# A change to a kernel

A Trainium2 kernel in raw Bass for eight cores. Each change is traced through the code before it is run; then its result is given, and at the end why.

## The inputs

From the reference program:

~~~python
D_MODEL = 1024
BATCH = 8
SEQ = 4096
DEPTH = 1
EPS = 1e-6
D_FF = 2816
CONV_CH = D_MODEL
CONV_WIDTH = 31
HEAD_DIM = 64
N_Q_HEADS = 16
N_KV_HEADS = 4
GROUP = N_Q_HEADS // N_KV_HEADS
WINDOW = 128
BLOCK = WINDOW
N_BUCKETS = 32
MAX_DISTANCE = 128
Q_W = N_Q_HEADS * HEAD_DIM
KV_W = N_KV_HEADS * HEAD_DIM
SPLITS = (2 * CONV_CH, Q_W, KV_W, KV_W, D_MODEL, D_MODEL)
IN_W = sum(SPLITS)
kernel_name = "hybrid_conformer_conv_swa_sink_macaron"
def setup_inputs(seed: int = 0) -> dict:
    key = jax.random.key(seed)
    ks = jax.random.split(key, 24)
    f32 = jnp.float32
    def w(k, shape, fan_in):
        return jax.random.normal(k, shape, f32) * (fan_in ** -0.5)
    def gain(k, n):
        return jnp.ones((n,), f32) + 0.01 * jax.random.normal(k, (n,), f32)
    return {
        "x": jax.random.normal(ks[0], (BATCH, SEQ, D_MODEL), f32),
        "ffn1_norm": gain(ks[1], D_MODEL),
        "ffn1_w_in": w(ks[2], (D_MODEL, 2 * D_FF), D_MODEL),
        "ffn1_w_out": w(ks[3], (D_FF, D_MODEL), D_FF),
        "mix_norm": gain(ks[4], D_MODEL),
        "w_in": w(ks[5], (D_MODEL, IN_W), D_MODEL),
        "conv_dw_kernel": w(ks[6], (CONV_WIDTH, CONV_CH), CONV_WIDTH),
        "conv_dw_bias": 0.01 * jax.random.normal(ks[7], (CONV_CH,), f32),
        "conv_ln_g": gain(ks[8], CONV_CH),
        "conv_ln_b": 0.01 * jax.random.normal(ks[9], (CONV_CH,), f32),
        "conv_w_proj": w(ks[10], (CONV_CH, D_MODEL), CONV_CH),
        "q_norm": gain(ks[11], HEAD_DIM),
        "k_norm": gain(ks[12], HEAD_DIM),
        "attn_sinks": jax.random.normal(ks[13], (N_Q_HEADS,), f32),
        "rel_bias": 0.1 * jax.random.normal(ks[14], (N_BUCKETS, N_Q_HEADS), f32),
        "attn_w_o": w(ks[15], (Q_W, D_MODEL), Q_W),
        "w_out": w(ks[16], (D_MODEL, D_MODEL), D_MODEL),
        "ffn2_norm": gain(ks[17], D_MODEL),
        "ffn2_w_in": w(ks[18], (D_MODEL, 2 * D_FF), D_MODEL),
        "ffn2_w_out": w(ks[19], (D_FF, D_MODEL), D_FF),
    }
~~~

## The kernel

This version passes the check below. Parts that the changes do not touch are left out, as marked.

~~~python
import math
from contextlib import ExitStack
import numpy as np
import concourse.bass as bass
import concourse.mybir as mybir
from concourse.bass_utils import run_bass_kernel_spmd
F32 = mybir.dt.float32
BF16 = mybir.dt.bfloat16
AF = mybir.ActivationFunctionType
ALU = mybir.AluOpType
S = 4096
D = 1024
DFF = 2816
FC = DFF // 128
KC = D // 128
EPS = 1e-6
CW = 31
T = 512
NT = S // T
QS = [(0, 6), (6, 12), (12, 17), (17, 22)]
NSLOT = 11
GRAN = 64
KB = 1024
ENGS = ["pe", "act", "dve", "pool", "sp"]
DMA_GBPS = 0.25e6
DMA_BOTH = 0.16e6
MARGIN = {"sp": 0.5, "pool": 2.0}
TABLE = {AF.Silu: "silu", AF.Tanh: "silu", AF.Exp: "nl", AF.Ln: "nl"}
class View:
    def __init__(self, get, toks, pt=None):
        self.get = get
        self.toks = toks
        self.pt = pt
    @property
    def ap(self):
        return self.get()
class Buf:
    def __init__(self, nc, name, off, shape, dtype):
        self.size = 4 if dtype == F32 else 2
        self.shape = tuple(shape)
        self.off = off
        self.t = nc.alloc_sbuf_tensor_at(name, [128] + list(shape), dtype, offset=off)
        self.idx = np.arange(int(np.prod(shape))).reshape(self.shape)
        self.cache = {}
    def v(self, *ix, p=None, f=None):
        key = str(ix)
        if key not in self.cache:
            el = self.idx[ix].ravel() * self.size + self.off
            self.cache[key] = [int(g) for g in np.unique(el // GRAN)]
        ap = self.t[(slice(None) if p is None else p,) + ix]
        if f:
            ap = f(ap)
        return View(lambda: ap, self.cache[key])
class Tile:
    def __init__(self, n, keep):
        self.n, self.keep = n, keep
        self.banks = None
        self.left = 0
        self.end = 0.0
        self.ops = []
class Op:
    __slots__ = ("eng", "fn", "deps", "cost", "table", "dma", "nbytes", "start", "end", "pos", "val", "raw", "i", "pts", "tag", "gate", "tr", "cast")
class Prog:
    def __init__(self):
        self.ops = []
        self.last_w = {}
        self.readers = {}
        self.last_dma = {}
    def add(self, eng, fn, reads, writes, cost, table=None, dma=None, nbytes=0, after=(), tag=""):
        o = Op()
        o.i = len(self.ops)
        o.eng, o.fn, o.cost, o.table, o.dma, o.nbytes, o.tag = eng, fn, cost, table, dma, nbytes, tag
# ... lines 73 to 110 left out
    def schedule(self):
# ... lines 112 to 124 left out
        bank = [(0.0, b, None) for b in range(8)]
# ... lines 126 to 129 left out
        INF = 1e18
# ... lines 131 to 165 left out
        def begin(e, i):
# ... lines 167 to 171 left out
            elif o.cast:
                for d in trs[-8:]:
                    t = max(t, d.end + 0.2)
                for j in due:
                    if j < i and wait["sp"][j] <= t:
                        return INF
            return t
        while done < len(ops):
            best = None
            due = [i for i in wait["sp"] if ops[i].tr]
            for e in ENGS:
                if not wait[e]:
                    continue
                if e == "pe":
# ... lines 186 to 190 left out
            if best is None:
                held = {}
                for o in ops:
                    for p in o.pts:
                        if p.banks is not None and p.left and left[o.i]:
                            held[p.name] = (o.i, o.tag, o.eng, [(ops[d].i, ops[d].tag, ops[d].eng) for d in o.deps if d in set(x.i for x in ops) and left[d] or d in wait[ops[d].eng]])
                raise ValueError(held, [(e, [(i, ops[i].tag, ops[i].eng) for i in sorted(wait[e])[:4]], len(bank)) for e in ENGS if wait[e]])
            t, e = best
            if e == "pe":
# ... lines 200 to 247 left out
            for p in o.pts:
# ... lines 249 to 251 left out
                if p.left == 0:
                    for b in p.banks:
                        bank.append((p.end, b, p))
                    bank.sort(key=lambda x: x[:2])
            o.pos = len(order[e])
            order[e].append(o)
            done += 1
            placed[pick] = True
            for s in succ[pick]:
                lat = 0.0 if (ops[s].eng == e and o.dma is None) else 0.2
                if ops[s].dma is not None:
                    lat += MARGIN[ops[s].eng]
                ready[s] = max(ready[s], o.end + lat)
                left[s] -= 1
                if not left[s]:
                    wait[ops[s].eng][s] = ready[s]
        self.order = order
        self.span = max(o.end for o in ops)
    def waits(self):
# ... lines 271 to 276 left out
        for o in seq:
            k = known[o.eng]
            need = []
            for d in o.deps:
                p = self.ops[d]
                if p.dma is None and o.dma is None and p.eng == o.eng and (o.eng == "pe" or d not in o.raw):
                    continue
                need.append(p)
            need.sort(key=lambda p: -p.end)
            w = {}
            for p in need:
# ... lines 288 to 291 left out
                for a, b in snap[p.i].items():
                    if k.get(a, 0) < b:
                        k[a] = b
            if o.dma is not None:
                dcnt[o.dma] = dcnt.get(o.dma, 0) + 16
                o.val = (o.dma, dcnt[o.dma])
# ... lines 298 to 302 left out
            snap[o.i] = s
            out[o.eng].append((list(w.items()), o))
        return out
def build():
    nc = bass.Bass("TRN2", target_bir_lowering=False, dynamic_dma_scratch_size=8192)
    es = ExitStack()
    P = Prog()
    def din(name, shape, dtype=F32):
        return nc.dram_tensor(name, shape, dtype, kind="ExternalInput").ap()
    def scr(name, shape, dtype):
        return nc.dram_tensor(name, shape, dtype).ap()
    x_d = din("x", [S, D])
    w1u_d = din("w1u", [FC, 128, 2048])
    w1d_d = din("w1d", [FC, 128, D])
    w2u_d = din("w2u", [FC, 128, 2048])
    w2d_d = din("w2d", [FC, 128, D])
    wb_d = din("wb", [16, 128, 2048])
    wq_d = din("wq", [6, 128, 2048])
    wm_d = din("wm", [8, 128, 2048])
    wo_d = din("wo", [4, 128, 2048])
    kk_d = din("kk", [8, 128, 768])
    cmask_d = din("cmask", [128, 8])
    eb_d = din("eb", [128, 4096])
    g1_d = din("g1", [D])
    g2_d = din("g2", [D])
    g3_d = din("g3", [D])
    lng_d = din("lng", [D])
    lnb_d = din("lnb", [D])
    cb_d = din("cb", [D])
    qkg_d = din("qkg", [128, 2])
    snk_d = din("snk", [128, 8])
    eye_d = din("eye", [128, 128])
    out_d = nc.dram_tensor("out", [S, D], F32, kind="ExternalOutput").ap()
    x1_d = scr("x1", [S, D], F32)
    x2_d = scr("x2", [S, D], F32)
    xn2_d = scr("xn2", [S, D], BF16)
    xn3_d = scr("xn3", [S, D], BF16)
    z_d = scr("z_s", [8, 128, 16, 256], BF16)
    cact_d = scr("cact_s", [S, D], BF16)
    sig_d = scr("sig_s", [NT, 16, 128, 512], F32)
    base = (nc.sbuf_base + 63) // 64 * 64
    top = [0]
    def buf(name, kb, shape, dtype):
        off = base + int(kb * KB)
        n = int(np.prod(shape)) * (4 if dtype == F32 else 2)
        assert off % 64 == 0 and off + n <= nc.sbuf_usable_end, (name, off + n)
        return Buf(nc, name, off, shape, dtype)
    gA = buf("gA", 0, [D], F32)
# ... lines 351 to 353 left out
    hid = [buf("hid%d" % i, [104, 110, 198][i], [6, T], BF16) for i in range(3)]
    wup = [buf("wup%d" % i, 116 + 6 * i, [KC, 256], BF16) for i in range(NSLOT)]
    wdn = [buf("wdn%d" % i, 120 + 6 * i, [D], BF16) for i in range(NSLOT)]
    hidX = buf("hidX", 176, [6, T], BF16)
    ident = buf("ident", 170, [128], BF16)
    xnA = [buf("xnA%d" % i, 182 + 2 * i, [D], BF16) for i in range(4)]
    tfA = [buf("tfA%d" % i, 190 + 2 * i, [T], F32) for i in range(4)]
    junkA = buf("junkA", 204, [D], BF16)
    lnb = buf("lnb_t", 4, [D], F32)
    lng = buf("lng_t", 190, [D], F32)
    y = buf("y", 8, [16, D], F32)
    hB = [buf("hB%d" % i, [206, 72, 80, 88, 96][i], [KC, T], BF16) for i in range(5)]
    cbias = buf("cbias", 104, [D], F32)
    so = [buf("so%d" % i, [108, 110, 172, 174, 176, 178][i], [D], BF16) for i in range(6)]
    wG = [buf("wG%d" % i, 116 + 4 * i, [KC, 256], BF16) for i in range(4)]
    wS = [buf("wS%d" % i, 132 + 4 * i, [KC, 256], BF16) for i in range(3)]
    zfm = [buf("zfm%d" % i, 144 + 4 * i, [16, 128], BF16) for i in range(2)]
    zsh = [buf("zsh%d" % i, 152 + 4.0625 * i, [16, 130], BF16) for i in range(4)]
    kk = [buf("kk%d" % i, 168.5 + 1.5 * i, [16 * 48], BF16) for i in range(2)]
    toep = [buf("toep%d" % i, 172 + 3 * i, [4, 3, 128], BF16) for i in range(3)]
    tfB = [buf("tfB%d" % i, [0, 2, 182, 184, 186, 188][i], [T], F32) for i in range(6)]
    EB = [buf("EB%d" % i, [194, 198, 202, 112][i], [D], F32) for i in range(4)]
    hMs = [buf("hM%d" % i, [88, 64][i], [KC, T], BF16) for i in range(2)]
    qns = [buf("qn%d" % i, [96, 206][i], [KC, T], BF16) for i in range(2)]
    kn = buf("kn", 72, [2, 8, 128], BF16)
    vb = buf("vb", 76, [8, 256], BF16)
    ob = [buf("o%d" % i, [80, 152][i], [KC, T], BF16) for i in range(2)]
    wQ = [buf("wQ%d" % i, [116, 120, 124, 128, 144, 148][i], [KC, 256], BF16) for i in range(6)]
    sq = [buf("sq%d" % i, 160 + i, [T], BF16) for i in range(3)]
    rs = [buf("rs%d" % i, 163 + 2 * i, [T], F32) for i in range(3)]
    et = [buf("et%d" % i, 169 + 2 * i, [2, T], BF16) for i in range(2)]
    pt = [buf("pt%d" % i, 173 + 2 * i, [2, T], BF16) for i in range(4)]
    tfM = [buf("tfM%d" % i, 182 + 2 * i, [T], F32) for i in range(4)]
    sg = [buf("sg%d" % i, 132 + 2 * i, [T], F32) for i in range(6)]
    xnM = [buf("xnM%d" % i, 104 + 2 * i, [D], BF16) for i in range(2)]
    gC = buf("gC", 190, [D], F32)
    xM = [buf("xM%d" % i, [0, 4, 108, 8, 12][i], [D], F32) for i in range(5)]
    wM = [buf("wM%d" % i, 8 + 4 * i, [KC, 256], BF16) for i in range(8)]
    wO = [buf("wO%d" % i, 40 + 4 * i, [2, D], BF16) for i in range(4)]
    cact = buf("cact", 56, [KC, T], BF16)
    mg = buf("mg", 64, [KC, T], BF16)
    sm = 214
    bones = buf("bones", sm, [128], BF16)
    ones = buf("ones", sm + 0.25, [64], BF16)
    mh = buf("mh", sm + 0.375, [8], F32)
    qkg = buf("qkg_t", sm + 0.4375, [2], F32)
    snk = buf("snk_t", sm + 0.5, [8], F32)
    ssb = [buf("ss%d" % i, sm + 0.5625 + 0.0625 * i, [4], F32) for i in range(4)]
    msb = [buf("ms%d" % i, sm + 0.8125 + 0.0625 * i, [4], F32) for i in range(4)]
    rsb = [buf("rstd%d" % i, sm + 1.0625 + 0.0625 * i, [4], F32) for i in range(4)]
    cmask = buf("cmask_t", sm + 1.3125, [8], BF16)
    bst = [buf("bst%d" % i, sm + 1.375 + 0.0625 * i, [12], F32) for i in range(4)]
    bmv = [buf("bmv%d" % i, sm + 1.625 + 0.0625 * i, [4, 2], F32) for i in range(2)]
    brs = [buf("brs%d" % i, sm + 1.75 + 0.0625 * i, [4], F32) for i in range(2)]
    ps = es.enter_context(nc.psum_tensor("ps", [128, 8, 512], F32))
    npt = [0]
    def bank(n=1, keep=0):
        npt[0] += 1
        p = Tile(n, keep)
        p.name = ("ps", npt[0])
        return p
    def PS(p, j=0, f=None):
        def get():
            a = ps[:, p.banks[j], :]
            return f(a) if f else a
        return View(get, [p.name], p)
    class Ring:
        def __init__(self, items):
            self.items, self.n = items, 0
        def next(self):
            r = self.items[self.n % len(self.items)]
            self.n += 1
            return r
    def mm(outs, mms, ins, cost, tag="", after=()):
        def fn(e):
            inst = None
            for (o, l, r, st, sp) in mms():
                inst = e.matmul(o, l, r, start=st, stop=sp)
            return inst
        return P.add("pe", fn, ins, outs, cost, tag=tag, after=after)
    def mm8(p, lhs, rhs, ins, k=KC, cols=512, tag="", after=()):
        return mm([PS(p)], lambda: [(ps[:, p.banks[0], 0:cols], lhs(i), rhs(i), i == 0, i == k - 1) for i in range(k)], ins,
                  k * (cols / 2400.0 + 0.0025), tag, after)
    def act(out, in_, func, n, bias=0.0, scale=1.0, accum=None, tag=""):
        ins = [in_]
        if isinstance(bias, View):
            ins.append(bias)
        outs = [out]
        if accum is not None:
            outs.append(accum)
        def fn(e):
            kw = dict(out=out.ap, in_=in_.ap, func=func, bias=bias.ap if isinstance(bias, View) else bias, scale=scale)
            if accum is not None:
                kw["accum_out"] = accum.ap
            return e.activation(**kw)
        return P.add("act", fn, ins, outs, max(0.29, 0.10 + n / 1200.0) + (0.08 if accum is not None else 0.0),
                     table=TABLE.get(func), tag=tag)
    def dve(fn, ins, outs, n, fixed=0.07, tag=""):
        return P.add("dve", fn, ins, outs, max(0.26, fixed + n / 960.0), tag=tag)
    def pool(fn, ins, outs, cost, tag=""):
        return P.add("pool", fn, ins, outs, cost, tag=tag)
    def dma(q, key, out, in_, ins, outs, nbytes, transpose=False, after=(), tag=""):
        if transpose:
            fn = lambda e: e.dma_start_transpose(out=out, in_=in_)
            cost = 4.8 * nbytes / (T * D * 2)
        else:
            fn = lambda e: e.dma_start(out=out, in_=in_)
            cost = 0.42 if q == "sp" else 0.7
        o = P.add(q, fn, ins, outs, cost, dma=key, nbytes=nbytes, after=after, tag=tag)
        o.tr = transpose
        o.cast = q == "pool" and nbytes >= 1 << 18
        return o
    def bcast_row(key, dst, src, after=()):
        dma("sp", key, dst.v().ap, src.partition_broadcast(128), [], [dst.v()], 128 * D * 4, after=after)
    dma("pool", "c5", ident.v().ap, eye_d, [], [ident.v()], 128 * 128 * 4)
    pool(lambda e: e.memset(mh.t[:], -0.5), [], [mh.v()], 0.2)
    def small_consts(after):
        dma("sp", "c2", qkg.v().ap, qkg_d, [], [qkg.v()], 1024, after=after)
        dma("sp", "c3", snk.v().ap, snk_d, [], [snk.v()], 4096, after=after)
        dma("pool", "c6", cmask.v().ap, cmask_d, [], [cmask.v()], 128 * 32, after=after)
        pool(lambda e: e.memset(ones.t[:], 1.0), [], [ones.v()], 0.2)
        pool(lambda e: e.memset(bones.t[:], 0.0), [], [bones.v()], 0.2)
        P.add("dve", lambda e: e.memset(bones.t[0:64, 0:64], 1.0), [], [bones.v()], 0.2)
        P.add("dve", lambda e: e.memset(bones.t[64:128, 64:128], 1.0), [], [bones.v()], 0.2)
        dve(lambda e: e.tensor_scalar_mul(out=qkg.t[:, 1:2], in0=qkg.t[:, 1:2], scalar1=8.0), [qkg.v()], [qkg.v()], 2)
# ... lines 479 to 482 left out
        s_, m_, r_ = ssb[k // 4], msb[k // 4], rsb[k // 4]
        c = slice(k % 4, k % 4 + 1)
        act(junk.v(), xblk.v(), AF.Square, D, accum=s_.v(c))
# ... lines 486 to 496 left out
    def load_tr(key, dst, src, row0, rtok, after=(), tag=""):
        return dma("sp", key, dst.v().ap, src[row0:row0 + T, :], rtok, [dst.v()], T * D * 2, transpose=True, after=after, tag=tag)
    def ffn(tag, wu_d, wd_d, x_src, x_tok, x_dst, dst_tok, first_norm, xn_src, xn_dst):
# ... lines 500 to 506 left out
        def load_x(s, i, after=()):
            got = []
            for tb in range(4):
                r0 = (4 * s + i) * T + tb * 128
                b = xb[4 * i + tb]
                got.append(dma("sp", "x%d" % (4 * i + tb), b.v().ap, x_src[r0:r0 + 128, :], [(x_tok, r0 // 128)], [b.v()], 128 * D * 4,
                               after=after, tag="x load"))
                if first_norm and (s, i, tb) == (0, 0, 0):
                    bcast_row("c0", gA, g1_d)
            return got
        def make_h(s, i):
            if first_norm:
                for tb in range(4):
                    xn = xnAr.next()
                    norm_block(xb[4 * i + tb], gA, xn, junkA, True)
                    hv = hs[i].v(slice(None), slice(128 * tb, 128 * tb + 128))
                    dma("sp", "t%d" % ((4 * i + tb) % 4), hv.ap, xn.t[:], [xn.v()], [hv], 128 * D * 2, transpose=True)
            else:
                r0 = (4 * s + i) * T
                load_tr("hA%d" % i, hs[i], xn_src, r0, [("xn3", r0 // 128 + tb) for tb in range(4)])
# ... lines 527 to 541 left out
        def slot(f):
            slot_of[f] = slots[cnt[0] % NSLOT]
            cnt[0] += 1
        def load_up(f, after=()):
            sl = slot_of[f]
            return dma("pool", "wu%d" % sl, wup[sl].v().ap, wu_d[f].rearrange("p (k n) -> p k n", n=256), [], [wup[sl].v()],
                       128 * 2048 * 4, after=after)
        def load_dn(f, after=()):
            sl = slot_of[f]
            return dma("pool", "wd%d" % sl, wdn[sl].v().ap, wd_d[f], [], [wdn[sl].v()], 128 * D * 4, after=after)
        def load_w(f, after=()):
            slot(f)
            load_up(f, after)
            load_dn(f, after)
        last = [None]
        def up(i, f0, f1, hd, base=0, keep=0):
            for f in range(f0, f1):
                sl = slot_of[f]
                ba, bb = bank(keep=keep), bank(keep=keep)
                for b, c0 in ((ba, 0), (bb, 128)):
                    last[0] = mm8(b, lambda kc, sl=sl, c0=c0: wup[sl].t[:, kc, c0:c0 + 128], lambda kc, i=i: hs[i].t[:, kc, :],
                                  [wup[sl].v(), hs[i].v()], tag="up")
                tf = tfAr.next()
                act(tf.v(), PS(ba), AF.Silu, T)
                hv = hd.v(f - f0 + base)
                dve(lambda e, v=PS(bb), tf=tf, hv=hv: e.tensor_tensor(out=hv.ap, in0=v.ap, in1=tf.t[:], op=ALU.mult),
                    [PS(bb), tf.v()], [hv], T)
# ... lines 569 to 581 left out
        def finish(s, i):
            for tb in range(4):
                r0 = (4 * s + i) * T + tb * 128
                xt = xb[4 * i + tb]
                dma("sp", "x%d" % (4 * i + tb), x_dst[r0:r0 + 128, :], xt.t[:], [xt.v()], [(dst_tok, r0 // 128)], 128 * D * 4)
                if xn_dst is not None:
                    k = xnAr.n % 4
                    xn = xnAr.next()
                    norm_block(xt, gB, xn, junkA, True)
                    dma("sp", "xo%d" % k, xn_dst[r0:r0 + 128, :], xn.t[:], [xn.v()], [("xn2", r0 // 128)], 128 * D * 2)
# ... lines 592 to 616 left out
            def pend(f0=f0, f1=f1, hd=hds[3]):
                down(3, f0, f1, hd)
# ... lines 619 to 646 left out
                    def pend(s=s, q=q, i=i, f0=f0, f1=f1, hd=hd):
                        down(i, f0, f1, hd)
                        if q == 3:
                            finish(s, i)
                            if s == 0:
                                load_x(1, i)
                                make_h(1, i)
# ... lines 654 to 658 left out
    def load_pair(key, dst, src):
        dma("pool", key, dst.v().ap, src.rearrange("p (k n) -> p k n", n=256), [], [dst.v()], 128 * 2048 * 4, tag="w")
    def load_kk(c):
        dma("pool", "kk%d" % (c % 2), kk[c % 2].v().ap, kk_d[c], [], [kk[c % 2].v()], 128 * 768 * 4)
# ... lines 663 to 667 left out
    def load_hb(t):
        load_tr("hB%d" % (t % 5), hB[t % 5], xn2_d, t * T, [("xn2", 4 * t + tb) for tb in range(4)], tag="hB")
# ... lines 670 to 704 left out
    def conv(s, c):
# ... lines 706 to 708 left out
        for G in range(4):
# ... lines 710 to 716 left out
            mm([PS(b)], lambda b=b, tp=tp, G=G: [
                (ps[:, b.banks[0], gi * 128:gi * 128 + 128], zs.t[:, 4 * G + gi, 2 - j:130 - j], tp.t[:, gi, j, :], j == 0, j == 2)
                for gi in range(4) for j in range(3)], [tp.v(), zs.v(slice(4 * G, 4 * G + 4))], 12 * 0.058, tag="conv")
            ch = 128 * c + 32 * G
            yv = y.v(slice(None), slice(ch, ch + 32), f=lambda a: a.rearrange("p r (g c) -> p g r c", g=4))
            dve(lambda e, v=PS(b, f=lambda a: a.rearrange("p (g r c) -> p g r c", g=4, r=16)), yv=yv, ch=ch: e.tensor_tensor(
                out=yv.ap, in0=v.ap,
                in1=cbias.t[:, ch:ch + 32].rearrange("p (g o c) -> p g o c", g=4, o=1).to_broadcast([128, 4, 16, 8]), op=ALU.add),
                [PS(b), cbias.v()], [yv], T, tag="conv")
    ln_n = [0]
    def lnorm(s, rows):
        n = len(rows)
        k = ln_n[0] % 2
        ln_n[0] += 1
        mv, rv = bmv[k], brs[k]
        for q, r in enumerate(rows):
            st = bst[r % 4]
            for j in range(2):
                dve(lambda e, r=r, j=j, st=st: e.bn_stats(out=st.t[:, 6 * j:6 * j + 6], in_=y.t[:, r, 512 * j:512 * j + 512]),
                    [y.v(r, slice(512 * j, 512 * j + 512))], [st.v(slice(6 * j, 6 * j + 6))], 512, tag="ln")
            dve(lambda e, q=q, st=st: e.bn_aggr(out=mv.t[:, q, :], in_=st.t[:]), [st.v()], [mv.v(q)], 50, tag="ln")
        pool(lambda e: e.tensor_scalar(out=rv.t[:, 0:n], in0=mv.t[:, 0:n, 1], scalar1=1.0, scalar2=4 * EPS,
                                       op0=ALU.mult, op1=ALU.add), [mv.v()], [rv.v()], 1.4, tag="ln")
        pool(lambda e: e.tensor_tensor(out=rv.t[:, 0:n], in0=rv.t[:, 0:n], in1=mh.t[:, 0:n], op=ALU.pow), [rv.v(), mh.v()], [rv.v()], 2.0, tag="ln")
        for q, r in enumerate(rows):
            yv = y.v(r)
            dve(lambda e, q=q, yv=yv: e.scalar_tensor_tensor(out=yv.ap, in0=yv.ap, scalar=mv.t[:, q, 0:1], in1=lng.t[:],
                                                             op0=ALU.subtract, op1=ALU.mult), [yv, mv.v(), lng.v()], [yv], D, tag="ln")
            dve(lambda e, q=q, yv=yv: e.scalar_tensor_tensor(out=yv.ap, in0=yv.ap, scalar=rv.t[:, q:q + 1], in1=lnb.t[:],
                                                             op0=ALU.mult, op1=ALU.add), [yv, rv.v(), lnb.v()], [yv], D, tag="ln")
            k_ = sor[s].n % len(sor[s].items)
            o = sor[s].next()
            act(o.v(), yv, AF.Silu, D, tag="ln")
            dma("sp", "so%d" % k_, cact_d.rearrange("(s m r) d -> s r m d", s=2, r=16)[s, r], o.t[:], [o.v()], [("cact", s, r)], 128 * D * 2, tag="ln")
    def load_hm(t):
        return load_tr("hM%d" % (t == 1), hMs[t == 1], xn2_d, t * T, [("xn2", 4 * t + tb) for tb in range(4)], tag="hM")
    def load_wq(j, after):
        dma("pool", "wQ%d" % j, wQ[j].v().ap, wq_d[j].rearrange("p (k n) -> p k n", n=256), [], [wQ[j].v()], 128 * 2048 * 4, after=after)
    for t in range(4):
        load_hb(t)
# ... lines 757 to 769 left out
        load_pair("wS%d" % k, wS[k], wb_d[8 + k])
    ng, ns = 2, 2
    for step in seq:
        if step[0] == "glu":
            if ng < 16:
                load_pair("wG%d" % (ng % 4), wG[ng % 4], wb_d[ng % 8])
                ng += 1
            glu(step[1], step[2])
            if step == ("glu", 0, 6):
                load_hb(4)
                bcast_row("c0", lng, lng_d)
                bcast_row("c1", lnb, lnb_d)
        elif step[0] == "gate":
            if ns < 16:
                load_pair("wS%d" % (ns % 3), wS[ns % 3], wb_d[8 + ns % 8])
                ns += 1
            m_ = gates(step[1], step[2])
            if step == ("gate", 0, 7):
                for t in range(5, 8):
                    load_hb(t)
            if step in (("gate", 0, 3), ("gate", 0, 5)):
                for j in range(step[2] - 3, step[2] - 1):
                    dma("sp", "eb%d" % j, EB[j].v().ap, eb_d[:, j * D:(j + 1) * D], [], [EB[j].v()], 128 * D * 4, after=[m_])
            if step == ("gate", 0, 7):
                for j in range(4):
                    act(EB[j].v(), EB[j].v(), AF.Exp, D)
                act(snk.v(), snk.v(), AF.Exp, 8)
            if step == ("gate", 1, 4):
                for j in range(6):
                    load_wq(j, [])
                load_hm(0)
        elif step[0] == "conv":
            conv(step[1], step[2])
        else:
            lnorm(step[1], range(step[2], step[3]))
    sqr, rsr, etr, ptr, tfMr, sgr, xMr, xnMr = (Ring(sq), Ring(rs), Ring(et), Ring(pt), Ring(tfM), Ring(sg), Ring(xM[:3]), Ring(xnM))
    def qkv(t, units):
        qn, hM = qns[t % 2], hMs[t == 1]
        slots = [(4 * t + n) % 8 for n in range(4)]
        for j in units:
            if j >= 10:
                vproj(t, j - 10)
                continue
            w = wQ[j // 2]
            c0 = 128 * (j % 2)
            b = bank(keep=3)
            mm8(b, lambda kc, w=w, c0=c0: w.t[:, kc, c0:c0 + 128], lambda kc: hM.t[:, kc, :], [w.v(), hM.v()], tag="qkv")
            s_ = sqr.next()
            act(s_.v(), PS(b), AF.Square, T, tag="qkv")
            b2 = bank()
            mm([PS(b2)], lambda b2=b2, s_=s_: [(ps[:, b2.banks[0], :], bones.t[:], s_.t[:], True, True)], [s_.v(), bones.v()], 0.31, tag="bones")
            r_ = rsr.next()
            act(r_.v(), PS(b2), AF.Ln, T, bias=64 * EPS, tag="qkv")
            act(r_.v(), r_.v(), AF.Exp, T, scale=-0.5, tag="qkv")
            if j < 8:
                ov = qn.v(j)
                gi = 0
            else:
                s0 = slots[0]
                ov = kn.v(j - 8, slice(s0, s0 + 4), f=lambda a: a.rearrange("p a n -> p (a n)"))
                gi = 1
            dve(lambda e, v=PS(b), r_=r_, ov=ov, gi=gi: e.scalar_tensor_tensor(
                out=ov.ap, in0=v.ap, scalar=qkg.t[:, gi:gi + 1], in1=r_.t[:], op0=ALU.mult, op1=ALU.mult),
                [PS(b), r_.v(), qkg.v()], [ov], T, tag="qkv")
    def vproj(t, n):
        hM = hMs[t == 1]
        slots = [(4 * t + n) % 8 for n in range(4)]
        b = bank()
        mm8(b, lambda kc: hM.t[:, kc, 128 * n:128 * n + 128], lambda kc: wQ[5].t[:, kc, :], [wQ[5].v(), hM.v()], cols=256, tag="v")
        vv = vb.v(slots[n])
        dve(lambda e, v=PS(b), vv=vv: e.tensor_copy(out=vv.ap, in_=v.ap[:, 0:256]), [PS(b)], [vv], 256)
    def att(t, n):
        o, qn = ob[t % 2], qns[t % 2]
        blk = 4 * t + n
        roles = [1] if blk == 0 else [0, 1]
        for p in range(2):
            bo = bank(2)
            made = []
            for role in roles:
                ks = (blk - 1 + role) % 8
                bs = bank(2, keep=2)
                last_s = mm([PS(bs)],
                            lambda bs=bs, p=p, ks=ks: [
                                (ps[:, bs.banks[i], :], kn.t[64 * i:64 * i + 64, p, ks, :],
                                 qn.t[64 * i:64 * i + 64, 4 * p:4 * p + 4, 128 * n:128 * n + 128], True, True) for i in range(2)],
                            [kn.v(p, ks), qn.v(slice(4 * p, 4 * p + 4), slice(128 * n, 128 * n + 128))], 0.33, tag="scores")
                e_ = etr.next()
                for i in range(2):
                    act(e_.v(i), PS(bs, i), AF.Exp, T, tag="exp")
                p_ = ptr.next()
                pool(lambda e, e_=e_, p_=p_, j=2 * p + role: e.tensor_tensor(
                    out=p_.t[:].rearrange("p a n -> p (a n)"), in0=e_.t[:].rearrange("p a n -> p (a n)"), in1=EB[j].t[:], op=ALU.mult),
                    [e_.v(), EB[2 * p + role].v()], [p_.v()], 2.2, tag="pt")
                made.append((role, ks, p_))
            for role, ks, p_ in made:
                st, sp = role == roles[0], role == roles[-1]
                def mms(bo=bo, p_=p_, ks=ks, st=st, sp=sp, p=p):
                    out = []
                    for i in range(2):
                        out.append((ps[64 * i:64 * i + 64, bo.banks[0], :], vb.t[:, ks, 64 * (2 * p + i):64 * (2 * p + i) + 64], p_.t[:, i, :], st, sp))
                    for i in range(2):
                        out.append((ps[64 * i:64 * i + 64, bo.banks[1], :], ones.t[:], p_.t[:, i, :], st, sp))
                    return out
                mm([PS(bo)], mms, [p_.v(), vb.v(ks), ones.v()], 0.56, tag="av", after=[last_s])
            d_ = tfMr.next()
            dve(lambda e, v=PS(bo, 1), d_=d_, p=p: e.tensor_tensor(
                out=d_.t[:].rearrange("p (g q) -> p g q", q=128), in0=v.ap.rearrange("p (g q) -> p g q", q=128),
                in1=snk.t[:, 4 * p:4 * p + 4].rearrange("p (g o) -> p g o", o=1).to_broadcast([128, 4, 128]), op=ALU.add),
                [PS(bo, 1), snk.v()], [d_.v()], T, tag="den")
            act(d_.v(), d_.v(), AF.Ln, T, tag="den")
            act(d_.v(), d_.v(), AF.Exp, T, scale=-1.0, tag="den")
            ov = o.v(slice(4 * p, 4 * p + 4), slice(128 * n, 128 * n + 128))
            dve(lambda e, v=PS(bo, 0), d_=d_, ov=ov: e.tensor_tensor(
                out=ov.ap, in0=v.ap.rearrange("p (g q) -> p g q", q=128),
                in1=d_.t[:].rearrange("p (g q) -> p g q", q=128), op=ALU.mult), [PS(bo, 0), d_.v()], [ov], T, tag="o")
    def merge(t, fcs):
        o = ob[t % 2]
        for fc in fcs:
            sgs = []
            for j in range(2):
                k = sgr.n % 6
                s_ = sgr.next()
                got = dma("sp", "ms%d" % k, s_.v().ap, sig_d[t, 2 * fc + j], [("sig", t, 2 * fc + j)], [s_.v()], 128 * T * 4, tag="sg")
                sgs.append((s_, got))
            for j, src, c0 in ((0, cact, 128), (1, o, 0)):
                b = bank()
                mm8(b, lambda kc, fc=fc, c0=c0: wM[fc].t[:, kc, c0:c0 + 128], lambda kc, src=src: src.t[:, kc, :], [wM[fc].v(), src.v()], tag="merge")
                s_ = sgs[j][0]
                dve(lambda e, v=PS(b), s_=s_: e.scalar_tensor_tensor(out=s_.t[:], in0=s_.t[:], scalar=1.0, in1=v.ap,
                                                                     op0=ALU.add, op1=ALU.mult), [PS(b), s_.v()], [s_.v()], T, tag="merge")
            mv = mg.v(fc)
            pool(lambda e, mv=mv, sgs=sgs: e.tensor_tensor(out=mv.ap, in0=sgs[0][0].t[:], in1=sgs[1][0].t[:], op=ALU.add),
                 [sgs[0][0].v(), sgs[1][0].v()], [mv], 1.3, tag="mg")
    def outp(t, tbs):
        for tb in tbs:
            r0 = t * T + 128 * tb
# ... lines 906 to 908 left out
            else:
                kx = xMr.n % 3
                xt = xMr.next()
            got = dma("sp", "xm%d" % kx, xt.v().ap, x1_d[r0:r0 + 128, :], [("x1", r0 // 128)], [xt.v()], 128 * D * 4, tag="xm")
            for hf in range(2):
                b = bank()
                mm8(b, lambda kc, tb=tb: mg.t[:, kc, 128 * tb:128 * tb + 128],
                    lambda kc, hf=hf: wO[kc // 2].t[:, kc % 2, 512 * hf:512 * hf + 512],
                    [mg.v(slice(None), slice(128 * tb, 128 * tb + 128))] + [w.v() for w in wO], tag="outp")
                xv = xt.v(slice(512 * hf, 512 * hf + 512))
                dve(lambda e, v=PS(b), xv=xv: e.scalar_tensor_tensor(out=xv.ap, in0=v.ap, scalar=0.5, in1=xv.ap,
                                                                     op0=ALU.mult, op1=ALU.add), [PS(b), xv], [xv], T, tag="outp")
            dma("sp", "xm%d" % kx, x2_d[r0:r0 + 128, :], xt.t[:], [xt.v()], [("x2", r0 // 128)], 128 * D * 4, tag="x2")
            kn_ = xnMr.n % 2
            xn = xnMr.next()
            norm_block(xt, gC, xn, xn, False)
            dma("sp", "xo%d" % kn_, xn3_d[r0:r0 + 128, :], xn.t[:], [xn.v()], [("xn3", r0 // 128)], 128 * D * 2, tag="xn3")
    def load_m(j):
        dma("pool", "wM%d" % j, wM[j].v().ap, wm_d[j].rearrange("p (k n) -> p k n", n=256), [], [wM[j].v()], 128 * 2048 * 4, after=[m_])
    def load_o(j):
        dma("pool", "wO%d" % j, wO[j].v().ap, wo_d[j].rearrange("p (k n) -> p k n", n=D), [], [wO[j].v()], 128 * 2048 * 4, after=[m_])
    def load_cact(t):
        load_tr("cact", cact, cact_d, t * T, [("cact", t // 4, r) for r in range(16)], tag="cact")
    for j in range(2):
        load_m(j)
    m_ = load_hm(1)
    for j in range(2, 8):
        load_m(j)
# ... lines 937 to 941 left out
    for t in range(NT + 1):
# ... lines 943 to 946 left out
        for n in range(4):
            if t < NT:
                att(t, n)
            if t + 1 < NT:
                qkv(t + 1, [[8, 0, 1, 2], [3, 10, 11, 9], [4, 5, 6], [7, 12, 13]][n])
            if t and n < 3:
                merge(t - 1, [range(0, 2), range(2, 5), range(5, 8)][n])
            if t and n == 3:
                outp(t - 1, range(4))
    ffn("c", w2u_d, w2d_d, x2_d, "x2", out_d, "out", False, xn3_d, None)
    P.schedule()
    lists = P.waits()
    fin = {}
    for o in P.ops:
        if o.dma is not None:
            fin[o.val[0]] = max(fin.get(o.val[0], 0), o.val[1])
    keys = [e for e in ENGS if e != "sp"] + sorted(fin)
    sems = {k: es.enter_context(nc.semaphore("s_" + k)) for k in keys}
    with es:
        with nc.Block() as block:
            def emit(name):
                def body(e):
                    for ws, o in lists[name]:
                        for k, v in ws:
                            e.wait_ge(sems[k], v)
                        inst = o.fn(e)
                        inst.then_inc(sems[o.val[0]], 16 if o.dma is not None else 1)
                    if name == "sp":
                        for k, v in fin.items():
                            e.wait_ge(sems[k], v)
                return body
            block.tensor(emit("pe"))
            block.scalar(emit("act"))
            block.vector(emit("dve"))
            block.gpsimd(emit("pool"))
            block.sync(emit("sp"))
    build.prog = P
    return nc
def bucket_of(d):
    if d < 16:
        return d
    val = np.log(np.float32(d) / np.float32(16)) / np.float32(math.log(128 / 16)) * np.float32(16)
    return min(16 + int(np.float32(val)), 31)
def lay_out(inp):
    a = {k: np.asarray(v, dtype=np.float32) for k, v in inp.items() if k != "x"}
    def pairs(w1, w2):
        n = w1.shape[1] // 128
        r = lambda w: w.reshape(KC, 128, n, 128).transpose(2, 1, 0, 3)
        return np.ascontiguousarray(np.concatenate([r(w1), r(w2)], axis=3).reshape(n, 128, 2048))
    win = a["w_in"]
    heads = np.array([[(2 * p + i) * 4 + g for i in range(2)] for p in range(2) for g in range(4)])
    rows = (heads[:, :, None] * 64 + np.arange(64)).reshape(-1)
    wq = win[:, 2048:3072][:, rows]
    wqk = np.concatenate([wq, win[:, 3072:3328]], axis=1)
    u = pairs(wqk[:, np.arange(1280).reshape(5, 2, 128)[:, 0].ravel()], wqk[:, np.arange(1280).reshape(5, 2, 128)[:, 1].ravel()])
    v = np.ascontiguousarray(win[:, 3328:3584].reshape(KC, 128, 256).transpose(1, 0, 2).reshape(1, 128, 2048))
    dk = a["conv_dw_kernel"]
    lags = np.zeros((8, 8, 16, 16, 3, 16), np.float32)
    for q in range(16):
        for b in range(3):
            for r in range(16):
                lag = 16 * b + r - q
                if 0 <= lag <= CW - 1:
                    lags[:, :, q, :, b, r] = dk[CW - 1 - lag].reshape(8, 16, 8).transpose(0, 2, 1)
    eb = np.full((128, 2, 2, 2, 4, 128), -1e4, np.float32)
    bk = np.array([bucket_of(d) for d in range(128)])
    kk, qq = np.meshgrid(np.arange(128), np.arange(128), indexing="ij")
    for role in range(2):
        dist = qq + 128 - kk if role == 0 else qq - kk
        ok = (dist >= 0) & (dist < 128)
        for p in range(2):
            for i in range(2):
                for g in range(4):
                    col = a["rel_bias"][bk[np.clip(dist, 0, 127)], (2 * p + i) * 4 + g]
                    eb[:, p, role, i, g, :] = np.where(ok, col, np.float32(-1e4))
    sk = a["attn_sinks"]
    snk = np.zeros((128, 8), np.float32)
    for p in range(2):
        for i in range(2):
            for g in range(4):
                snk[64 * i:64 * i + 64, 4 * p + g] = sk[(2 * p + i) * 4 + g]
    return {
        "w1u": pairs(a["ffn1_w_in"][:, :DFF], a["ffn1_w_in"][:, DFF:]),
        "w1d": a["ffn1_w_out"].reshape(FC, 128, D),
        "w2u": pairs(a["ffn2_w_in"][:, :DFF], a["ffn2_w_in"][:, DFF:]),
        "w2d": a["ffn2_w_out"].reshape(FC, 128, D),
        "wb": np.concatenate([pairs(win[:, 1024:2048], win[:, 0:1024]), pairs(win[:, 3584:4608], win[:, 4608:5632])]),
        "wq": np.concatenate([u, v]),
        "wm": pairs(a["attn_w_o"][rows], a["conv_w_proj"]),
        "wo": np.ascontiguousarray(a["w_out"].reshape(4, 2, 128, D).transpose(0, 2, 1, 3).reshape(4, 128, 2048)),
        "kk": lags.reshape(8, 128, 768),
        "cmask": np.repeat(np.eye(8, dtype=np.float32), 16, axis=0),
        "eb": eb.reshape(128, 4096),
        "g1": a["ffn1_norm"], "g2": a["mix_norm"], "g3": a["ffn2_norm"],
        "lng": a["conv_ln_g"], "lnb": a["conv_ln_b"], "cb": a["conv_dw_bias"],
        "qkg": np.ascontiguousarray(np.stack([np.tile(a["q_norm"], 2), np.tile(a["k_norm"], 2)], axis=1)),
        "snk": snk,
        "eye": np.eye(128, dtype=np.float32),
    }
_NC_CACHE = {}
def kernel(**inputs):
    ncores = 8
    if "nc" not in _NC_CACHE:
        _NC_CACHE["nc"] = build()
    nc = _NC_CACHE["nc"]
    x = np.ascontiguousarray(np.asarray(inputs["x"], dtype=np.float32))
    shared = lay_out(inputs)
    in_maps = [dict(shared, x=x[b]) for b in range(ncores)]
    res = run_bass_kernel_spmd(nc, in_maps, core_ids=list(range(ncores)))
    return np.stack([np.asarray(r["out"], dtype=np.float32) for r in res.results], axis=0)
~~~

## The check

Each version is built for the chip and then run in the instruction-level simulator with its race detector on. The run must end, and the outputs must be finite and agree with the reference within bounds. A version can fail by a data race, a semaphore race, a deadlock, NaN or inf, wrong values, a read of memory that it has not written, or a refusal by the build. The simulator fills memory that was never written with NaN and refuses most reads of bytes that still belong to an earlier tile.

## Change 1, to the kernel above

~~~diff
--- before.py
+++ after.py
@@ -322,7 +322,7 @@
     wo_d = din("wo", [4, 128, 2048])
     kk_d = din("kk", [8, 128, 768])
     cmask_d = din("cmask", [128, 8])
-    eb_d = din("eb", [128, 4096])
+    eb_d = din("eb", [128, 3072])
     g1_d = din("g1", [D])
     g2_d = din("g2", [D])
     g3_d = din("g3", [D])
@@ -372,7 +372,7 @@
     kk = [buf("kk%d" % i, 168.5 + 1.5 * i, [16 * 48], BF16) for i in range(2)]
     toep = [buf("toep%d" % i, 172 + 3 * i, [4, 3, 128], BF16) for i in range(3)]
     tfB = [buf("tfB%d" % i, [0, 2, 182, 184, 186, 188][i], [T], F32) for i in range(6)]
-    EB = [buf("EB%d" % i, [194, 198, 202, 112][i], [D], F32) for i in range(4)]
+    EB = [buf("EB%d" % i, 194 + 6 * i, [3, T], F32) for i in range(2)]
     hMs = [buf("hM%d" % i, [88, 64][i], [KC, T], BF16) for i in range(2)]
     qns = [buf("qn%d" % i, [96, 206][i], [KC, T], BF16) for i in range(2)]
     kn = buf("kn", 72, [2, 8, 128], BF16)
@@ -381,8 +381,8 @@
     wQ = [buf("wQ%d" % i, [116, 120, 124, 128, 144, 148][i], [KC, 256], BF16) for i in range(6)]
     sq = [buf("sq%d" % i, 160 + i, [T], BF16) for i in range(3)]
     rs = [buf("rs%d" % i, 163 + 2 * i, [T], F32) for i in range(3)]
-    et = [buf("et%d" % i, 169 + 2 * i, [2, T], BF16) for i in range(2)]
-    pt = [buf("pt%d" % i, 173 + 2 * i, [2, T], BF16) for i in range(4)]
+    et = [buf("et%d" % i, 169 + 3 * i, [3, T], BF16) for i in range(2)]
+    pt = [buf("pt%d" % i, [175, 178, 112][i], [3, T], BF16) for i in range(3)]
     tfM = [buf("tfM%d" % i, 182 + 2 * i, [T], F32) for i in range(4)]
     sg = [buf("sg%d" % i, 132 + 2 * i, [T], F32) for i in range(6)]
     xnM = [buf("xnM%d" % i, 104 + 2 * i, [D], BF16) for i in range(2)]
@@ -788,11 +788,13 @@
                 for t in range(5, 8):
                     load_hb(t)
             if step in (("gate", 0, 3), ("gate", 0, 5)):
-                for j in range(step[2] - 3, step[2] - 1):
-                    dma("sp", "eb%d" % j, EB[j].v().ap, eb_d[:, j * D:(j + 1) * D], [], [EB[j].v()], 128 * D * 4, after=[m_])
+                j = (step[2] - 3) // 2
+                dma("sp", "eb%d" % j, EB[j].v().ap, eb_d[:, j * 1536:(j + 1) * 1536].rearrange("p (a n) -> p a n", n=T), [], [EB[j].v()],
+                    128 * 1536 * 4, after=[m_])
             if step == ("gate", 0, 7):
-                for j in range(4):
-                    act(EB[j].v(), EB[j].v(), AF.Exp, D)
+                for j in range(2):
+                    for i in range(3):
+                        act(EB[j].v(i), EB[j].v(i), AF.Exp, T)
                 act(snk.v(), snk.v(), AF.Exp, 8)
             if step == ("gate", 1, 4):
                 for j in range(6):
@@ -841,47 +843,71 @@
     def att(t, n):
         o, qn = ob[t % 2], qns[t % 2]
         blk = 4 * t + n
-        roles = [1] if blk == 0 else [0, 1]
+        new, old = blk % 8, (blk - 1) % 8
+        lo = 0 if blk else 1
+        mp = slice(None) if blk else slice(0, 64)
+        rows = range(2) if blk else range(1)
+        q0 = 128 * n
         for p in range(2):
+            bs = bank(4, keep=2)
+            keys = [old, new]
+            def scores(bs=bs, p=p):
+                out = []
+                for hf in range(lo, 2):
+                    for i in range(2):
+                        out.append((ps[:, bs.banks[i], 256 * hf:256 * hf + 256], kn.t[64 * i:64 * i + 64, p, keys[hf], :],
+                                    qn.t[64 * i:64 * i + 64, 4 * p:4 * p + 4, q0 + 64 * hf:q0 + 64 * hf + 64], True, True))
+                for i in range(2):
+                    for r in rows:
+                        out.append((ps[64 * r:64 * r + 64, bs.banks[2 + i], 0:256],
+                                    kn.t[64 * i:64 * i + 64, p, keys[1 - r], 64 * r:64 * r + 64],
+                                    qn.t[64 * i:64 * i + 64, 4 * p:4 * p + 4, q0 + 64 * r:q0 + 64 * r + 64], True, True))
+                return out
+            kv = [kn.v(p, k) for k in keys[lo:]]
+            last_s = mm([PS(bs)], scores, kv + [qn.v(slice(4 * p, 4 * p + 4), slice(q0, q0 + 128))], 0.45, tag="scores")
+            e_, p_ = etr.next(), ptr.next()
+            for i in range(2):
+                c = slice(256 * lo, T)
+                ev, pv, bv = e_.v(i, c), p_.v(i, c), EB[p].v(i, c)
+                act(ev, PS(bs, i, lambda a, c=c: a[:, c]), AF.Exp, T - 256 * lo, tag="exp")
+                pool(lambda e, ev=ev, pv=pv, bv=bv: e.tensor_tensor(out=pv.ap, in0=ev.ap, in1=bv.ap, op=ALU.mult),
+                     [ev, bv], [pv], 1.15, tag="pt")
+            for i in range(2):
+                act(e_.v(2, slice(256 * i, 256 * i + 256), p=mp), PS(bs, 2 + i, lambda a: a[mp, 0:256]), AF.Exp, 256, tag="exp")
+            ev, pv, bv = e_.v(2, p=mp), p_.v(2, p=mp), EB[p].v(2, p=mp)
+            pool(lambda e, ev=ev, pv=pv, bv=bv: e.tensor_tensor(out=pv.ap, in0=ev.ap, in1=bv.ap, op=ALU.mult),
+                 [ev, bv], [pv], 1.15, tag="pt")
             bo = bank(2)
-            made = []
-            for role in roles:
-                ks = (blk - 1 + role) % 8
-                bs = bank(2, keep=2)
-                last_s = mm([PS(bs)],
-                            lambda bs=bs, p=p, ks=ks: [
-                                (ps[:, bs.banks[i], :], kn.t[64 * i:64 * i + 64, p, ks, :],
-                                 qn.t[64 * i:64 * i + 64, 4 * p:4 * p + 4, 128 * n:128 * n + 128], True, True) for i in range(2)],
-                            [kn.v(p, ks), qn.v(slice(4 * p, 4 * p + 4), slice(128 * n, 128 * n + 128))], 0.33, tag="scores")
-                e_ = etr.next()
-                for i in range(2):
-                    act(e_.v(i), PS(bs, i), AF.Exp, T, tag="exp")
-                p_ = ptr.next()
-                pool(lambda e, e_=e_, p_=p_, j=2 * p + role: e.tensor_tensor(
-                    out=p_.t[:].rearrange("p a n -> p (a n)"), in0=e_.t[:].rearrange("p a n -> p (a n)"), in1=EB[j].t[:], op=ALU.mult),
-                    [e_.v(), EB[2 * p + role].v()], [p_.v()], 2.2, tag="pt")
-                made.append((role, ks, p_))
-            for role, ks, p_ in made:
-                st, sp = role == roles[0], role == roles[-1]
-                def mms(bo=bo, p_=p_, ks=ks, st=st, sp=sp, p=p):
-                    out = []
+            def mms(bo=bo, p_=p_, p=p):
+                out = []
+                def lhs(w, i, k, rr):
+                    return ones.t[rr, :] if w else vb.t[rr, k, 64 * (2 * p + i):64 * (2 * p + i) + 64]
+                for w in range(2):
+                    for hf in range(lo, 2):
+                        for i in range(2):
+                            out.append((ps[64 * i:64 * i + 64, bo.banks[hf], 256 * w:256 * w + 256], lhs(w, i, keys[hf], slice(None)),
+                                        p_.t[:, i, 256 * hf:256 * hf + 256], w == 0, w == 1 and hf not in rows))
+                for w in range(2):
                     for i in range(2):
-                        out.append((ps[64 * i:64 * i + 64, bo.banks[0], :], vb.t[:, ks, 64 * (2 * p + i):64 * (2 * p + i) + 64], p_.t[:, i, :], st, sp))
-                    for i in range(2):
-                        out.append((ps[64 * i:64 * i + 64, bo.banks[1], :], ones.t[:], p_.t[:, i, :], st, sp))
-                    return out
-                mm([PS(bo)], mms, [p_.v(), vb.v(ks), ones.v()], 0.56, tag="av", after=[last_s])
+                        for r in rows:
+                            rr = slice(64 * r, 64 * r + 64)
+                            out.append((ps[64 * i:64 * i + 64, bo.banks[r], 256 * w:256 * w + 256], lhs(w, i, keys[1 - r], rr),
+                                        p_.t[rr, 2, 256 * i:256 * i + 256], w == 0 and r < lo, w == 1))
+                return out
+            mm([PS(bo)], mms, [p_.v(), ones.v()] + [vb.v(k) for k in keys[lo:]], 0.85, tag="av", after=[last_s])
             d_ = tfMr.next()
-            dve(lambda e, v=PS(bo, 1), d_=d_, p=p: e.tensor_tensor(
-                out=d_.t[:].rearrange("p (g q) -> p g q", q=128), in0=v.ap.rearrange("p (g q) -> p g q", q=128),
-                in1=snk.t[:, 4 * p:4 * p + 4].rearrange("p (g o) -> p g o", o=1).to_broadcast([128, 4, 128]), op=ALU.add),
-                [PS(bo, 1), snk.v()], [d_.v()], T, tag="den")
+            for hf in range(2):
+                dv = d_.v(slice(256 * hf, 256 * hf + 256), f=lambda a: a.rearrange("p (g q) -> p g q", q=64))
+                dve(lambda e, v=PS(bo, hf, lambda a: a[:, 256:512].rearrange("p (g q) -> p g q", q=64)), dv=dv, p=p: e.tensor_tensor(
+                    out=dv.ap, in0=v.ap, in1=snk.t[:, 4 * p:4 * p + 4].rearrange("p (g o) -> p g o", o=1).to_broadcast([128, 4, 64]), op=ALU.add),
+                    [PS(bo, hf), snk.v()], [dv], 256, tag="den")
             act(d_.v(), d_.v(), AF.Ln, T, tag="den")
             act(d_.v(), d_.v(), AF.Exp, T, scale=-1.0, tag="den")
-            ov = o.v(slice(4 * p, 4 * p + 4), slice(128 * n, 128 * n + 128))
-            dve(lambda e, v=PS(bo, 0), d_=d_, ov=ov: e.tensor_tensor(
-                out=ov.ap, in0=v.ap.rearrange("p (g q) -> p g q", q=128),
-                in1=d_.t[:].rearrange("p (g q) -> p g q", q=128), op=ALU.mult), [PS(bo, 0), d_.v()], [ov], T, tag="o")
+            for hf in range(2):
+                dv = d_.v(slice(256 * hf, 256 * hf + 256), f=lambda a: a.rearrange("p (g q) -> p g q", q=64))
+                ov = o.v(slice(4 * p, 4 * p + 4), slice(q0 + 64 * hf, q0 + 64 * hf + 64))
+                dve(lambda e, v=PS(bo, hf, lambda a: a[:, 0:256].rearrange("p (g q) -> p g q", q=64)), dv=dv, ov=ov: e.tensor_tensor(
+                    out=ov.ap, in0=v.ap, in1=dv.ap, op=ALU.mult), [PS(bo, hf), dv], [ov], 256, tag="o")
     def merge(t, fcs):
         o = ob[t % 2]
         for fc in fcs:
@@ -1009,6 +1035,7 @@
                 if 0 <= lag <= CW - 1:
                     lags[:, :, q, :, b, r] = dk[CW - 1 - lag].reshape(8, 16, 8).transpose(0, 2, 1)
     eb = np.full((128, 2, 2, 2, 4, 128), -1e4, np.float32)
+    ebx = np.zeros((128, 2, 3, 2, 4, 64), np.float32)
     bk = np.array([bucket_of(d) for d in range(128)])
     kk, qq = np.meshgrid(np.arange(128), np.arange(128), indexing="ij")
     for role in range(2):
@@ -1019,6 +1046,12 @@
                 for g in range(4):
                     col = a["rel_bias"][bk[np.clip(dist, 0, 127)], (2 * p + i) * 4 + g]
                     eb[:, p, role, i, g, :] = np.where(ok, col, np.float32(-1e4))
+    for p in range(2):
+        for i in range(2):
+            ebx[:, p, i, 0] = eb[:, p, 0, i, :, :64]
+            ebx[:, p, i, 1] = eb[:, p, 1, i, :, 64:]
+            ebx[:64, p, 2, i] = eb[:64, p, 1, i, :, :64]
+            ebx[64:, p, 2, i] = eb[64:, p, 0, i, :, 64:]
     sk = a["attn_sinks"]
     snk = np.zeros((128, 8), np.float32)
     for p in range(2):
@@ -1036,7 +1069,7 @@
         "wo": np.ascontiguousarray(a["w_out"].reshape(4, 2, 128, D).transpose(0, 2, 1, 3).reshape(4, 128, 2048)),
         "kk": lags.reshape(8, 128, 768),
         "cmask": np.repeat(np.eye(8, dtype=np.float32), 16, axis=0),
-        "eb": eb.reshape(128, 4096),
+        "eb": ebx.reshape(128, 3072),
         "g1": a["ffn1_norm"], "g2": a["mix_norm"], "g3": a["ffn2_norm"],
         "lng": a["conv_ln_g"], "lnb": a["conv_ln_b"], "cb": a["conv_dw_bias"],
         "qkg": np.ascontiguousarray(np.stack([np.tile(a["q_norm"], 2), np.tile(a["k_norm"], 2)], axis=1)),
~~~

### Trace

1. Inventory of the hunks, in order.
   - `eb_d` goes from [128, 4096] to [128, 3072].
   - `EB` goes from four [D] tiles to two [3, T] F32 tiles at 194 and 200 KB.
   - `et` becomes two [3, T] tiles. `pt` becomes three, at 175, 178 and 112 KB.
   - The eb DMAs become one per `EB` tile, and the Exp over `EB` goes row by row.
   - `att` takes a four-bank `bs` tile and one two-bank `bo` tile per p. Scores, the Pool multiply, av, den and o are all regrouped by query half.
   - `lay_out` fills `ebx` and ships it as "eb".

2. Space. Each `EB` tile holds 3*512*4 = 6144 B, so they cover 194-200 and 200-206 KB. `qn1` starts at 206, and `gC` and `lng` end at 194. `et` holds 3072 B per tile: 169-172 and 172-175. `pt` covers 175-178, 178-181 and 112-115. `tfM` begins at 182, `rs` ends at 169, `xM[2]` ends at 112 and `wQ0` begins at 116. Nothing live in the attention phase overlaps. Earlier tenants (`toep`, `so`, `hid2`, `tfA`, `junkA`) share bytes, and `Buf.v` names those by 64-byte granule in `toks`. The body of `add` is left out, but granules are the key it receives, and every new offset is a multiple of 64.

3. Who writes `EB` before its first read? ("gate", 0, 3) gives j = 0 and ("gate", 0, 5) gives j = 1. The source columns are 0:1536 and 1536:3072, rearranged to [128, 3, 512], which matches the destination. Keys eb0 and eb1 are each used once, so no two DMAs in flight share a semaphore. At ("gate", 0, 7) six ACTs cover all three rows of both tiles, in place. The multiply in `att` reads those same granules.

4. Is every element of `ebx` filled? Slots 0 and 1 take all partitions for both halves. Slot 2 takes :64 from role 1 and 64: from role 0. No zero is left over, which Exp would turn into a weight of 1. The flattened order (p, slot, half, g, q) puts head half i, query half hf at `EB[p].v(i)` columns 256*hf. Slot 2 has (i, g, q), so i sits at columns 256*i.

5. Does the window survive the split? For queries 0..63, old keys need kk > q, which can be any of 128. New keys need kk <= q < 64, so only new keys 0:64 matter. For queries 64..127, all new keys can matter and only old keys 64:128. In `scores`, hf=0 uses `keys[0]` = old and hf=1 uses new. Row r=0 uses `keys[1]` with keys 0:64, and r=1 uses `keys[0]` with keys 64:128. That matches `ebx`. No valid pair is lost or counted twice.

6. Scores on the banks. Operands for i sit at partitions 64*i, so i is a row tile. i=0 writes banks[0] and banks[2]; i=1 writes banks[1] and banks[3]. The PSUM page of the Trainium skill warns that two row tiles into one bank × quadrant collide; here they never share a bank. Column tiles r=0 and r=1 in bank 2+i write separate quadrants. Each of these matmuls starts and stops alone, so a later `start` clearing bits of the bank loses no sum. Moving data is 4 x 64 = 256 columns and the output is 256 wide.

7. av flags for blk=5 (lo=0, rows 0 and 1). With w=0, four matmuls with start=True hit (bank hf, partitions 64*i), each a different bank or quadrant pair. They clear the bits of the whole bank there and set columns 0:256. With w=1, start=False meets clear bits in columns 256:512 and overwrites. Then the K=64 matmuls all have start False and add onto set bits in both column halves. No start falls between an opening and its additions in the same bank × quadrants. The last write to each is w=1 with stop=True.

8. av for blk=0: lo=1, rows=range(1). hf=1 opens bank 1 with start at w=0 and stops at w=1, since 1 is not in rows. Bank 0 is first touched by r=0, w=0, where `r < lo` gives start=True; w=1 then overwrites clear bits and stops. Both banks are completely written. Can uninitialised data enter? Exp and multiply write columns 256:512 of rows 0 and 1, and partitions 0:64 of row 2. The matmuls read exactly `p_.t[:, i, 256:512]` and `p_.t[0:64, 2, ...]`. `scores` reads only new keys, the first block's slot 0. PSUM partitions 64: of banks 2 and 3 are unwritten, and `mp` keeps ACT out of them.

9. Row tiles in av: operands at 64*r write bank r, so rows 0 and 1 differ in bank. The preceding matmuls use K=128 and are not another tile of that tiling mode; the TensorE page gives matmuls program order of start and completion. The one semaphore increment on the last matmul therefore covers the list.

10. blk=31, the last: new = 7, old = 6, q0 = 384, and the half-1 query slice ends at 512 = T. In bounds.

11. den and o. `dv` for half hf is columns 256*hf as (g, q=64). The denominator comes from bank hf columns 256:512 and numerators from 0:256, both in (g, q) order. `snk` broadcasts to [128, 4, 64]. `ov` is chunks 4p:4p+4, columns q0+64*hf on, also [128, 4, 64]. Each DVE instruction has one PSUM tensor, which is legal. Pool reads only `e_` and `EB`, both SBUF. Closures bind `c`, `ev`, `pv`, `bv`, `dv` and `p` by default, and `keys`, `rows`, `q0`, `mp` are per call.

12. Ring reuse: `etr` has 2 and `ptr` has 3. ACT's next write of the same `e_` shares granules with Pool's read, and Pool's next write of `p_` shares them with av's read, declared as `p_.v()`. All banks of a tile share one token, so exp waits for the whole score list.

13. Can banks run out for ever? `bs` needs 4 with keep=2, so two banks remain for `bo`. A `qkv` bank keeps 3 back for its `b2`. `bs` is freed by ACT alone, with no further bank needed; `bo` is freed by DVE after ACT on `d_`. Merge and v tiles are freed by DVE. `bo` does not wait for its own six-bank grant: `bo` comes after its own `bs`, whose scores have already run. The selection lines of `schedule`, and those that tie a reused bank to its former readers, are partly left out, so this rests on the printed `keep` arguments and `bank.append((p.end, b, p))`.

14. Weighing. Values, masks, flags and memory all close. The riskiest new access is the w=1 accumulation with start=False into columns no start addressed. It is closed by `w == 0` opening the same bank × quadrants first, and for blk=0 by `w == 0 and r < lo`. Residual risk lies in the four-bank tile inside the unseen allocator. The forecast is a pass.

Verdict before the run: it passes the check (chance of passing: 82 in 100).

### Result

The version passed the check. It also gave the right result on a Trainium2 chip.

## Why change 1 passed

A near version failed with a data race:

~~~text
PsumBankConflict: PSUM bank conflict (core 0): PE WRITE(ps) and the earlier PE WRITE(ps) both use PSUM bank 5, partitions 0-31, and nothing orders them: the earlier instruction is PE instruction #7292 and engine PE is only synchronized with PE instructions through #7279. PSUM collision: two Tensor Engine matmuls from different row tiles (stationary operands at SBUF partitions 0 and 64, tiling mode 64x64) write the same PSUM bank quadrant (partitions 0-63 and 0-63) without ordering. The PE array runs different row tiles of one tiling mode concurrently; on trn2 this is NRT error 1004 (PSUM_COLLISION) at 4 or more fp32 columns per matmul and silently wrong sums at 1-2 columns.
[cut]
~~~

From that version to this one:

~~~diff
--- before.py
+++ after.py
@@ -850,5 +850,5 @@
         q0 = 128 * n
         for p in range(2):
-            bs = bank(3, keep=2)
+            bs = bank(4, keep=2)
             keys = [old, new]
             def scores(bs=bs, p=p):
@@ -860,5 +860,5 @@
                 for i in range(2):
                     for r in rows:
-                        out.append((ps[64 * r:64 * r + 64, bs.banks[2], 256 * i:256 * i + 256],
+                        out.append((ps[64 * r:64 * r + 64, bs.banks[2 + i], 0:256],
                                     kn.t[64 * i:64 * i + 64, p, keys[1 - r], 64 * r:64 * r + 64],
                                     qn.t[64 * i:64 * i + 64, 4 * p:4 * p + 4, q0 + 64 * r:q0 + 64 * r + 64], True, True))
@@ -867,45 +867,46 @@
             last_s = mm([PS(bs)], scores, kv + [qn.v(slice(4 * p, 4 * p + 4), slice(q0, q0 + 128))], 0.45, tag="scores")
             e_, p_ = etr.next(), ptr.next()
-            for i in range(3):
-                c = slice(256 * lo, T) if i < 2 else slice(None)
-                pp = None if i < 2 else mp
-                f = (lambda a, c=c: a[:, c]) if i < 2 else (lambda a: a[mp, :])
-                act(e_.v(i, c, p=pp), PS(bs, i, f), AF.Exp, T, tag="exp")
-                ev, pv, bv = e_.v(i, c, p=pp), p_.v(i, c, p=pp), EB[p].v(i, c, p=pp)
+            for i in range(2):
+                c = slice(256 * lo, T)
+                ev, pv, bv = e_.v(i, c), p_.v(i, c), EB[p].v(i, c)
+                act(ev, PS(bs, i, lambda a, c=c: a[:, c]), AF.Exp, T - 256 * lo, tag="exp")
                 pool(lambda e, ev=ev, pv=pv, bv=bv: e.tensor_tensor(out=pv.ap, in0=ev.ap, in1=bv.ap, op=ALU.mult),
                      [ev, bv], [pv], 1.15, tag="pt")
+            for i in range(2):
+                act(e_.v(2, slice(256 * i, 256 * i + 256), p=mp), PS(bs, 2 + i, lambda a: a[mp, 0:256]), AF.Exp, 256, tag="exp")
+            ev, pv, bv = e_.v(2, p=mp), p_.v(2, p=mp), EB[p].v(2, p=mp)
+            pool(lambda e, ev=ev, pv=pv, bv=bv: e.tensor_tensor(out=pv.ap, in0=ev.ap, in1=bv.ap, op=ALU.mult),
+                 [ev, bv], [pv], 1.15, tag="pt")
             bo = bank(2)
             def mms(bo=bo, p_=p_, p=p):
                 out = []
-                oc = [ps[:, b, :].rearrange("p (g h q) -> p h g q", g=4, h=2) for b in bo.banks]
+                def lhs(w, i, k, rr):
+                    return ones.t[rr, :] if w else vb.t[rr, k, 64 * (2 * p + i):64 * (2 * p + i) + 64]
                 for w in range(2):
-                    def lhs(i, k, r=None):
-                        rr = slice(None) if r is None else slice(64 * r, 64 * r + 64)
-                        return ones.t[rr, :] if w else vb.t[rr, k, 64 * (2 * p + i):64 * (2 * p + i) + 64]
                     for hf in range(lo, 2):
                         for i in range(2):
-                            out.append((oc[w][64 * i:64 * i + 64, hf], lhs(i, keys[hf]),
-                                        p_.t[:, i, 256 * hf:256 * hf + 256].rearrange("p (g q) -> p g q", g=4), True, False if hf in rows else True))
+                            out.append((ps[64 * i:64 * i + 64, bo.banks[hf], 256 * w:256 * w + 256], lhs(w, i, keys[hf], slice(None)),
+                                        p_.t[:, i, 256 * hf:256 * hf + 256], w == 0, w == 1 and hf not in rows))
                 for w in range(2):
-                    def lhs(i, k, r=None):
-                        rr = slice(None) if r is None else slice(64 * r, 64 * r + 64)
-                        return ones.t[rr, :] if w else vb.t[rr, k, 64 * (2 * p + i):64 * (2 * p + i) + 64]
                     for i in range(2):
                         for r in rows:
-                            out.append((oc[w][64 * i:64 * i + 64, r], lhs(i, keys[1 - r], r),
-                                        p_.t[64 * r:64 * r + 64, 2, 256 * i:256 * i + 256].rearrange("p (g q) -> p g q", g=4), r < lo, True))
+                            rr = slice(64 * r, 64 * r + 64)
+                            out.append((ps[64 * i:64 * i + 64, bo.banks[r], 256 * w:256 * w + 256], lhs(w, i, keys[1 - r], rr),
+                                        p_.t[rr, 2, 256 * i:256 * i + 256], w == 0 and r < lo, w == 1))
                 return out
             mm([PS(bo)], mms, [p_.v(), ones.v()] + [vb.v(k) for k in keys[lo:]], 0.85, tag="av", after=[last_s])
             d_ = tfMr.next()
-            dve(lambda e, v=PS(bo, 1), d_=d_, p=p: e.tensor_tensor(
-                out=d_.t[:].rearrange("p (g q) -> p g q", q=128), in0=v.ap.rearrange("p (g q) -> p g q", q=128),
-                in1=snk.t[:, 4 * p:4 * p + 4].rearrange("p (g o) -> p g o", o=1).to_broadcast([128, 4, 128]), op=ALU.add),
-                [PS(bo, 1), snk.v()], [d_.v()], T, tag="den")
+            for hf in range(2):
+                dv = d_.v(slice(256 * hf, 256 * hf + 256), f=lambda a: a.rearrange("p (g q) -> p g q", q=64))
+                dve(lambda e, v=PS(bo, hf, lambda a: a[:, 256:512].rearrange("p (g q) -> p g q", q=64)), dv=dv, p=p: e.tensor_tensor(
+                    out=dv.ap, in0=v.ap, in1=snk.t[:, 4 * p:4 * p + 4].rearrange("p (g o) -> p g o", o=1).to_broadcast([128, 4, 64]), op=ALU.add),
+                    [PS(bo, hf), snk.v()], [dv], 256, tag="den")
             act(d_.v(), d_.v(), AF.Ln, T, tag="den")
             act(d_.v(), d_.v(), AF.Exp, T, scale=-1.0, tag="den")
-            ov = o.v(slice(4 * p, 4 * p + 4), slice(128 * n, 128 * n + 128))
-            dve(lambda e, v=PS(bo, 0), d_=d_, ov=ov: e.tensor_tensor(
-                out=ov.ap, in0=v.ap.rearrange("p (g q) -> p g q", q=128),
-                in1=d_.t[:].rearrange("p (g q) -> p g q", q=128), op=ALU.mult), [PS(bo, 0), d_.v()], [ov], T, tag="o")
+            for hf in range(2):
+                dv = d_.v(slice(256 * hf, 256 * hf + 256), f=lambda a: a.rearrange("p (g q) -> p g q", q=64))
+                ov = o.v(slice(4 * p, 4 * p + 4), slice(q0 + 64 * hf, q0 + 64 * hf + 64))
+                dve(lambda e, v=PS(bo, hf, lambda a: a[:, 0:256].rearrange("p (g q) -> p g q", q=64)), dv=dv, ov=ov: e.tensor_tensor(
+                    out=ov.ap, in0=v.ap, in1=dv.ap, op=ALU.mult), [PS(bo, hf), dv], [ov], 256, tag="o")
     def merge(t, fcs):
         o = ob[t % 2]
~~~

The easiest place to break is `scores`. The small matmuls for i=0 and i=1 take their stationary operands at partitions 0 and 64, so they are different row tiles in 64x64 mode. Here `ps[64 * r:64 * r + 64, bs.banks[2 + i], 0:256]`, with `bank(4, keep=2)`, gives each row tile its own bank.

The near version wrote both into `bs.banks[2]`, separated only by columns `256 * i`. Its message names exactly that: operands at 0 and 64, both writing partitions 0-63 of bank 5, with nothing ordering them. The pair is not named. Likely it is in block 0's `scores`, where rows is `range(1)` and i=0, i=1 stand next to each other; av there has only r=0.

From block 1 the near av also put r=0 and r=1 into one bank per w. Now `bo.banks[r]` ties the bank to the row tile.

The deciding rule is in the message and in the PSUM page of the Trainium skill: row tiles of one mode must not write one bank × quadrant unordered.

The near av also issued start=True for hf=0 and then hf=1 in one bank, clearing bits that the later additions needed (not run). Now only w=0 starts, one time per bank and output half, and w=1 fills columns whose bits are clear.

The trace in hindsight. The forecast was right. Step 6 decided it: "i=0 writes banks[0] and banks[2]; i=1 writes banks[1] and banks[3]", and step 9 did the same for av with bank r. Steps 7 and 8 closed the start flags. Recounted against the code, one detail is off: step 5 says that the old keys for queries 0..63 can be any of 128, but kk > q admits only keys 1 to 127. Key 0 is computed and masked by `ebx`, so nothing changes. The other steps hold. Step 13 rested on left-out lines of `schedule` and a guess at what `keep` does; the build and the run settle that the four-bank tile finds its banks. The reuse of banks, whose lines are also left out, raised no race in the simulator, and the chip run gave right values.

To carry over. When half-height matmuls with stationary operands at partitions 0 and 64 are packed together, check that no two of different row tiles write the same PSUM bank and quadrant, even at disjoint columns. Then check that no second start falls in a bank and quadrant whose sums are still open.
